# A change to a kernel

A Trainium2 kernel in Tile. Each change is traced through the code before it is run; then its result is given, and at the end why.

## The inputs

From the reference program:

~~~python
D_MODEL = 1024
BATCH = 1
SEQ = 2048
DEPTH = 1
N_META = 16
GRID_W = 64
HEAD_DIM = 64
N_Q_HEADS = 8
N_KV_HEADS = 2
GQA_GROUP = N_Q_HEADS // N_KV_HEADS
ATTN_WIDTH = N_Q_HEADS * HEAD_DIM
KV_WIDTH = N_KV_HEADS * HEAD_DIM
FOURIER_GROUPS = 8
FOURIER_GROUP_DIM = 64
FOURIER_WIDTH = FOURIER_GROUPS * FOURIER_GROUP_DIM
MIX_WIDTH = FOURIER_WIDTH + ATTN_WIDTH
IN_WIDTH = 2 * FOURIER_WIDTH + ATTN_WIDTH + 2 * KV_WIDTH + ATTN_WIDTH
SPLIT_POINTS = (FOURIER_WIDTH, 2 * FOURIER_WIDTH, 2 * FOURIER_WIDTH + ATTN_WIDTH,
                2 * FOURIER_WIDTH + ATTN_WIDTH + KV_WIDTH,
                2 * FOURIER_WIDTH + ATTN_WIDTH + 2 * KV_WIDTH)
Q_BLOCK = 128
ROPE_THETA = 10000.0
AXIS_ROT_DIM = HEAD_DIM // 2
AXIS_N_FREQ = AXIS_ROT_DIM // 2
EPS = 1e-6
CHUNK = 64
QBLK = 128
P_DIM = 256
MLA_HEADS = 8
Q_LORA = 256
KV_LORA = 128
NOPE_D = 64
ROPE_D = 32
V_D = 64
ML_HEADS = 4
ML_HD = 128
ML_W = ML_HEADS * ML_HD
CONV_K = 4
MIX_W = MLA_HEADS * V_D + ML_W
TOP_K = 2
def setup_inputs(seed=0):
    out = dict(first_inputs(seed))
    for name, value in second_inputs(seed + 1).items():
        if name != "x":
            out[name + "_2"] = value
    return out
def setup_inputs(seed=0):
    import zlib
    import numpy as np
    out = dict(_drawn_inputs(seed))
    spreads = {}
    factors = {'b_fmix': 3.063,
     'q_norm_g': 8.0,
     'k_norm_g': 8.0,
     'q_norm_g_2': 5.097,
     'kv_norm_g_2': 4.708,
     'b_igate_2': 64.0,
     'ml_skip_2': 12.637,
     'b_router_group_2': 55.755,
     'b_router_expert_2': 23.401,
     'norm_ple_g_2': 38.911,
     'conv_b_2': 6.967,
     'mh_norm_g_2': 6.497,
     'norm_ffn_g_2': 3.478}
    for name, (base, spread) in spreads.items():
        noise = np.random.default_rng([zlib.crc32(name.encode()), seed]).standard_normal(out[name].shape)
        drawn = base * np.exp(spread * noise) if base else spread * noise
        out[name] = __import__('jax').numpy.asarray(drawn.astype(out[name].dtype))
    for name, factor in factors.items():
        out[name] = (out[name] * factor).astype(out[name].dtype)
    return out
~~~

## The kernel

This version passes the check below. Parts that the changes do not touch are left out, as marked.

~~~python
import itertools
import math
from contextlib import ExitStack
import numpy as np
import concourse.bass as bass
import concourse.tile as tile
from concourse import mybir
from concourse.masks import make_identity
F32 = mybir.dt.float32
F32R = mybir.dt.float32r
BF = mybir.dt.bfloat16
I32 = mybir.dt.int32
AF = mybir.ActivationFunctionType
ALU = mybir.AluOpType
AX = mybir.AxisListType
PSUM = bass.MemoryType.PSUM
EPS = 1e-6
S = 2048
NM = 16
L = S + NM
D = 1024
class Env:
# ... lines 23 to 34 left out
    def scratch(self, name, shape):
        if name not in self.d:
            self.d[name] = self.nc.dram_tensor("scr_" + name, list(shape), F32, kind="Internal").ap()
        return self.d[name]
    def constants(self, pool):
# ... lines 40 to 44 left out
        self.ones = pool.tile([128, 64], F32, name="ones")
        nc.gpsimd.memset(self.ones, 1.0)
# ... lines 47 to 52 left out
def split(e, hi, lo, src, scale=None, eng=None):
    nc = e.nc
    if scale is None:
        nc.scalar.activation(hi, src, AF.Copy)
        (eng or nc.vector).tensor_tensor(lo, src, f32(hi), op=ALU.subtract)
    else:
        nc.scalar.activation(hi, src, AF.Copy, scale=scale)
# ... lines 60 to 65 left out
def rstd_pow(e, ssq, n):
    nc = e.nc
    nc.vector.tensor_scalar(ssq, ssq, 1.0 / n, EPS, op0=ALU.mult, op1=ALU.add)
    nc.gpsimd.tensor_tensor(ssq, ssq, e.mhalf[:ssq.shape[0], :ssq.shape[1]], op=ALU.pow)
def rstd(e, pool, ssq, n):
    nc = e.nc
    v = pool.tile(list(ssq.shape), F32, name="rs_v")
    r = pool.tile(list(ssq.shape), F32, name="rs_r")
    nc.vector.tensor_scalar(v, ssq, 1.0 / n, EPS, op0=ALU.mult, op1=ALU.add)
    nc.vector.reciprocal(ssq, v)
    nc.scalar.activation(r, ssq, AF.Sqrt)
    nc.vector.tensor_mul(v, v, r)
    nc.vector.tensor_mul(v, v, r)
    nc.vector.tensor_scalar(v, v, -0.5, 1.5, op0=ALU.mult, op1=ALU.add)
# ... lines 80 to 86 stand in the diff
POOL_Z = range(17)
def phase_a(e, beside):
    nc, tc, d = e.nc, e.tc, e.d
    FIN = e.scratch("FIN", [L, 512])
    FG = e.scratch("FG", [512, S])
    AG = e.scratch("AG", [512, S])
    QT = e.scratch("QT", [512, S])
    KT = e.scratch("KT", [128, L])
    V = e.scratch("V", [L, 128])
    w_in = d["w_in"][0]
    x = d["x"][0]
    with ExitStack() as st:
# ... lines 99 to 101 left out
        ld = pool("a_ld", 2)
# ... lines 103 to 106 left out
        ut.append(early.enter_context(e.pool("a_u1", 1)))
        wk = early.enter_context(e.pool("a_wk", 2))
# ... lines 109 to 115 left out
        chunks = [("fin", 0, 512), ("kv", 1536, 256), ("q", 1024, 512), ("fg", 512, 512), ("ag", 1792, 512)]
        U = {}
        pend = []
        budget = iter(range(HEAD))
        mhi = cst.tile([128, 8, 16], F32R, name="mhi")
        mlo = cst.tile([128, 8, 16], F32R, name="mlo")
        def prep(t):
            n = NM if t == 16 else 128
# ... lines 124 to 145 left out
        def qk_post(name, p, t, n, r0):
# ... lines 147 to 151 left out
            nc.vector.reduce_sum(ss[:n, :nh], sq[:n, :nh], axis=AX.X)
# ... lines 153 to 157 left out
            if t != 16:
                cs = ld.tile([128, 2, 64], F32, name="cs")
                nc.sync.dma_start(cs, d["rope1"][r0:r0 + 128])
                t1 = wk.tile([128, 8, 64], F32, name="t1", bufs=3)
                t2 = wk.tile([128, 8, 64], F32, name="t2", bufs=1)
                nc.vector.tensor_mul(t1[:, :nh], qn[:, :nh], cs[:, 0:1, :].to_broadcast([128, nh, 64]))
# ... lines 164 to 169 left out
                nc.vector.tensor_add(t1[:, :nh], t1[:, :nh], t2[:, :nh])
                src = t1
            pend.append((name, src, nh, n, r0))
        def qk_store():
            name, src, nh, n, r0 = pend.pop(0)
# ... lines 175 to 179 left out
            nc.scalar.activation(qt[:, :nh // 2, :n], pp[:, :nh // 2, :n], AF.Copy)
# ... lines 181 to 186 left out
        for half in range(2):
            toks = list(range(8 * half, 8 * half + 8)) + ([16] if half == 0 else [])
            for ci, (name, c0, cn) in enumerate(chunks):
                whi = wp.tile([128, 8, 512], F32R, name="whi")
                wlo = wp.tile([128, 8, 512], F32R, name="wlo")
                for k in range(8):
                    ws = ld.tile([128, 512], F32, name="ws", bufs=3)
                    nc.sync.dma_start(ws[:, :cn], w_in[k * 128:(k + 1) * 128, c0:c0 + cn])
                    split(e, whi[:, k, :cn], wlo[:, k, :cn], ws[:, :cn], gcol[:, k:k + 1])
                if name in ("fin", "kv", "q"):
                    for i, t in enumerate(toks):
                        n = NM if t == 16 else 128
# ... lines 199 to 213 left out
                        if name == "fin":
                            ev = ev_.tile([128, 512], F32, name="ev")
                            nc.vector.tensor_copy(ev[:n], p[:n])
                            l0 = 0 if t == 16 else NM + t * 128
                            nc.sync.dma_start(FIN[l0:l0 + n, :], ev[:n])
                            continue
                        if name == "kv":
                            vv = wk.tile([128, 128], F32, name="vv")
                            nc.scalar.activation(vv[:n], p[:n, 128:256], AF.Copy)
# ... lines 223 to 228 left out
                else:
                    dst = FG if name == "fg" else AG
                    for m in range(4):
                        for q in range(2 * half, 2 * half + 2):
                            if half == 0 and name == "ag" and q == 0:
# ... lines 234 to 247 left out
def rope1_table():
# ... lines 249 to 253 left out
    ang = np.concatenate([row[:, None] * fr, col[:, None] * fr], axis=-1)
    c, s = np.cos(ang.astype(np.float64)), np.sin(ang.astype(np.float64))
    t = np.stack([np.repeat(c, 2, axis=1), np.stack([-s, s], axis=-1).reshape(S, 64)], axis=1)
    return t.astype(np.float32)
def fourier_tables():
# ... lines 259 to 261 left out
    for a in range(24):
        for j in range(2):
            l = 2 * a + j + 48 * l2
            for k2 in range(22):
                ang = tau * ((k2 * l) % L) / L
# ... lines 267 to 278 left out
    nrm = 1.0 / math.sqrt(L * 64)
# ... lines 280 to 285 left out
def fourier(e, psum, side):
    nc, d = e.nc, e.d
    FIN = e.scratch("FIN", [L, 512])
# ... lines 289 to 291 left out
    with ExitStack() as st:
# ... lines 293 to 304 left out
        with e.pool("b_1", 2, side=side) as wk:
            m1 = wk.tile([86, 24, 88], F32, name="m1", bufs=1)
            nc.sync.dma_start(m1, d["dft1"])
            for a in range(24):
# ... lines 309 to 315 left out
                nc.scalar.activation(y, p[:88], AF.Copy)
# ... lines 317 to 324 left out
        wk = pool("b_2", 2)
        for c in range(4):
            fr = wk.tile([128, 2, 48, 43], F32, name="fr", bufs=1)
            y2 = wk.tile([96, 22, 128], F32, name="y2", bufs=1)
            nc.sync.dma_start(y2, YD.rearrange("k r c -> r k c")[:, :, c * 128:(c + 1) * 128])
            for k2 in range(22):
                nq = 2 if k2 == 0 else 4
                p = psum()[:, :192].rearrange("p (q k) -> p q k", q=4)
                nc.tensor.matmul(p[:, :nq, :], y2[:, k2], m2[:, :nq * 48], start=True, stop=True)
                nc.scalar.activation(fr[:, :, :, k2], p[:, 0:2, :], AF.Copy)
                if k2:
                    nc.vector.tensor_copy(fr[:, :, :, 43 - k2], p[:, 2:4, :])
# ... lines 337 to 343 stand in the diff
                    nc.tensor.matmul(p, ab[:, r, c, :], frf[:, r, NM + q * 512:NM + (q + 1) * 512], start=r == 0, stop=r == 1)
                o = wk.tile([128, 512], F32, name="o")
                nc.vector.scalar_tensor_tensor(o, p, bf[:, c:c + 1], fg, op0=ALU.add, op1=ALU.mult)
                nc.sync.dma_start(MIXT[c * 128:(c + 1) * 128, q * 512:(q + 1) * 512], o)
                yield
def phase_c(e, side):
    nc, tc, d = e.nc, e.tc, e.d
    AG = e.scratch("AG", [512, S])
    QT = e.scratch("QT", [512, S])
    KT = e.scratch("KT", [128, L])
    V = e.scratch("V", [L, 128])
# ... lines 355 to 360 stand in the diff
        near = lambda n, b, **k: st.enter_context(e.pool(n, b, side=other, **k))
        far = lambda n, b, **k: st.enter_context(e.pool(n, b, side=side, **k))
        qp = [far("c_q0", 1)]
        kp = [far("c_k0", 1)]
        ld = far("c_ld", 1)
        hd = far("c_hd", 3)
        pmx = far("c_pmx", 2, space=PSUM)
        K = {}
        Q = {}
        def load_kv(g):
            kh = kp[g].tile([128, L], F32R, name="kh")
            kl = kp[g].tile([65, L], F32R, name="kl")
            for half in range(2):
                kf = ld.tile([128, L // 2], F32, name="kf")
                c = slice(half * (L // 2), (half + 1) * (L // 2))
                for r in range(2):
                    nc.sync.dma_start(kf[r * 64:(r + 1) * 64], KT[g * 64:(g + 1) * 64, c])
                nc.scalar.activation(kh[:, c], kf, AF.Copy)
                nc.vector.tensor_sub(kl[0:64, c], kf[0:64], f32(kh[0:64, c]))
            nc.vector.tensor_copy(kl[64:65, :].rearrange("p (a b) -> p a b", b=48), e.ones[64:65, None, :48].to_broadcast([1, 43, 48]))
            vf = ld.tile([128, 17, 64], F32, name="vf")
            nc.sync.dma_start(vf[:, :16, :], V[:S, g * 64:(g + 1) * 64].rearrange("(t p) c -> p t c", p=128))
            nc.sync.dma_start(vf[:NM, 16, :], V[S:L, g * 64:(g + 1) * 64])
            vv = kp[g].tile([128, 17, 128], F32R, name="vv")
            for p, sl in ((128, slice(0, 16)), (NM, slice(16, 17))):
                split(e, vv[:p, sl, :64], vv[:p, sl, 64:], vf[:p, sl])
# ... lines 387 to 393 stand in the diff
            t2 = q.tile([65, QB], F32R, name="t2")
            nc.scalar.activation(t1[0:64], qf, AF.Copy)
            nc.scalar.activation(t2[0:64], qf, AF.Copy)
            nc.vector.tensor_sub(t1[64:128], qf, f32(t1[0:64]))
            ag = q.tile([64, QB], F32, name="ag")
# ... lines 399 to 414 stand in the diff
            nc.vector.reduce_max(m, mx, axis=AX.X)
            return m
        def max_turn(u, m):
            t2 = Q[u][1]
            p = pmx.tile([128, 512], F32, name="pmx")
            nc.tensor.transpose(p[:8, :128], m, e.ident)
            nm = hd.tile([8, 128], F32R, name="nm")
            nc.vector.tensor_scalar(nm, p[:8, :128], -1.0, None, op0=ALU.mult)
            nc.gpsimd.dma_start(t2[64:65, :].rearrange("p (a b) -> p a b", b=128), nm)
        NU = 8 * NB
# ... lines 425 to 431 stand in the diff
        yield
        qp.append(far("c_q1", 1))
        beside = fourier(e, lambda: pmx.tile([128, 512], F32, name="pmx"), side)
        kp.append(near("c_k1", 1))
        qp.append(near("c_q2", 1))
        wk = near("c_wk", 3)
        pss = near("c_ps", 2, space=PSUM)
        po = near("c_po", 2, space=PSUM)
        load_q(1)
        P, A, Z = {}, {}, {}
        def scores(u, i):
            kh, kl, vv = K[u // NB // 4]
            t1, t2, ag, mx = Q[u]
            k0, n = KTS[i]
            p = pss.tile([128, QB], F32, name="ps")
            for j in range(QB // 512):
                c = slice(j * 512, (j + 1) * 512)
# ... lines 449 to 455 stand in the diff
            ph = wk.tile([128, QB], F32R, name="ph", bufs=4)
            pl = wk.tile([128, QB], F32R, name="pl", bufs=4)
# ... lines 458 to 464 stand in the diff
            n = KTS[i][1]
            ph, pl = P.pop((u, i))
            if i == 0:
                A[u] = [po.tile([128, 512], F32, name="acc") for j in range(QB // 512)]
            for j in range(QB // 512):
                if j:
                    between()
                c = slice(j * 512, (j + 1) * 512)
                if i:
                    nc.tensor.matmul(A[u][j][:64], vv[:n, i, :64], pl[:n, c], start=False, stop=False)
                nc.tensor.matmul(A[u][j], vv[:n, i], ph[:n, c], start=i == 0, stop=i == 16)
                if i == 0:
                    nc.tensor.matmul(A[u][j][:64], vv[:n, i, :64], pl[:n, c], start=False, stop=False)
            if i == 16:
                finish(u)
        def finish(u):
            h, b = divmod(u, NB)
            ag = Q[u][2]
            z = Z.pop(u)
            o = wk.tile([64, QB], F32, name="o", bufs=OB)
            for j, acc in enumerate(A.pop(u)):
# ... lines 486 to 499 stand in the diff
        todo = []
        turn = None
        def next_max(i):
            nonlocal turn
            if todo:
                max_step(*todo.pop(0))
                if not todo:
                    turn = i + 1, u + 1, max_done(u + 1)
        for n, (u, i) in enumerate(steps):
            if i == 8 and u + 2 < NU:
                if (u + 2) // NB // 4 not in K:
# ... lines 511 to 521 stand in the diff
            next_max(i)
            if i >= 13 or i % 4 == 3:
                next(beside, None)
                if i >= 14:
                    next(beside, None)
        for n in range(len(steps) - LAG, len(steps)):
            values(*steps[n], lambda: None)
        for _ in beside:
            pass
def load_split(*args, **kw):
    g = split_steps(*args, **kw)
    w = next(g)
# ... lines 534 to 559 left out
def project_out(e, MIX, w, res, g, name, post, early):
    nc, tc, d = e.nc, e.tc, e.d
    with ExitStack() as st:
# ... lines 563 to 566 left out
        ld = pool("ld", 2)
# ... lines 568 to 572 left out
        def load(t):
            mf = ld.tile([128, 8, 128], F32, name="mf")
            nc.sync.dma_start(mf, MIX.rearrange("(k p) s -> p k s", p=128)[:, :, t * 128:(t + 1) * 128])
            M[t] = mf
        def halve(t):
            mh = mp[t > 0].tile([128, 8, 128], F32R, name="mh")
            ml = mp[t > 0].tile([128, 8, 128], F32R, name="ml")
            split(e, mh, ml, M.pop(t))
            return mh, ml
        W = []
        for j in range(2):
            W.append(load_split(e, wp, stage, w, 1024, 512, f"w{j}", c0=j * 512))
# ... lines 585 to 593 left out
        mp.append(pool("m1", 2))
# ... lines 595 to 598 left out
        nc.sync.dma_start(gb, bcast_row(g, 128, D))
        run = post(wk2, sm, pt, gb)
        for t in range(16):
# ... lines 602 to 611 left out
            y = y_.pop() if y_ else op.tile([128, D], F32, name="y")
# ... lines 613 to 631 left out
def phase_e(e, then):
# ... lines 633 to 642 left out
    with ExitStack() as st:
        pool = lambda n, b, **k: st.enter_context(e.pool(n, b, **k))
        cst = pool("e_cst", 1)
        ld = pool("e_ld", 3)
        ut = pool("e_ut", 2)
        wk = pool("e_wk", 2)
# ... lines 649 to 656 left out
        nc.sync.dma_start(gq[:, :256], bcast_row(d["q_norm_g_2"], 128, 256))
        nc.sync.dma_start(gq[:, 256:], bcast_row(d["kv_norm_g_2"], 128, 128))
# ... lines 659 to 661 left out
        for k in range(8):
            ws = ld.tile([128, 512], F32, name="ws")
# ... lines 664 to 667 left out
        fh, fl = load_split(e, wp, ld, w_in, 1024, 1024, "f", gcol, 416)
# ... lines 669 to 677 left out
        def prep(g):
            hi = ut.tile([128, 8, GB], F32R, name="uhi")
            lo = ut.tile([128, 8, GB], F32R, name="ulo")
            for i in range(GB // 128):
                t = g * (GB // 128) + i
                xt = ld.tile([128, D], F32, name="xt", bufs=2)
# ... lines 684 to 698 left out
        def tm_store():
            t, cn = pend.pop(0)
# ... lines 701 to 712 left out
        for g in range(NG):
# ... lines 714 to 717 left out
            hi, lo = U.pop(g)
            for i in range(GB // 128):
# ... lines 720 to 737 left out
                pend.append((t, cn))
# ... lines 739 to 744 left out
            for m in range(8):
# ... lines 746 to 750 left out
                if m < 4:
# ... lines 752 to 754 left out
                    for k in range(1, 4):
                        nc.vector.scalar_tensor_tensor(ev, xm[:, m, k:k + GB], taps[:, m, k:k + 1], ev, op0=ALU.mult, op1=ALU.add)
# ... lines 757 to 766 left out
def phase_r(e):
# ... lines 768 to 773 left out
    with tc.tile_pool(name="r", bufs=1) as sb:
# ... lines 775 to 782 left out
        nc.vector.tensor_scalar(n, a, 1.0 / (2 * math.pi), 12582912.0, op0=ALU.mult, op1=ALU.add)
        nc.vector.tensor_scalar(n, n, 12582912.0, None, op0=ALU.subtract)
        for c in (c1, c2, c3):
            nc.vector.scalar_tensor_tensor(a, n, -c, a, op0=ALU.mult, op1=ALU.add)
        o = sb.tile([128, 3, 256], F32, name="o")
        nc.vector.tensor_scalar(n, a, -1.0, math.pi, op0=ALU.mult, op1=ALU.add)
        nc.vector.tensor_tensor(o[:, 0], a, n, op=ALU.min)
        nc.vector.tensor_scalar(n, a, -1.0, -math.pi, op0=ALU.mult, op1=ALU.add)
# ... lines 791 to 794 left out
        nc.vector.tensor_scalar(a, a, math.pi / 2, None, op0=ALU.add)
# ... lines 796 to 799 left out
def phase_f(e, then):
# ... lines 801 to 812 left out
    with ExitStack() as st:
# ... lines 814 to 817 left out
        X = {}
        def load(g):
# ... lines 820 to 826 left out
            X[g] = xh, xl
# ... lines 828 to 851 left out
        xp.append(pool("f_x1", 1))
        ld = pool("f_ld", 2)
        wk = pool("f_wk", 2)
        ps = pool("f_ps", 6, space=PSUM)
        e.stage = ld
        for g in range(S // GB):
            c = slice(g * GB, (g + 1) * GB)
            cs = ld.tile([128, 2, GB], F32, name="cs")
            for i, T in enumerate((CT, ST)):
                nc.sync.dma_start(cs[:, i, :], bass.AP(tensor=T.tensor, offset=T.offset + g * GB, ap=[[0, 4], [S, 32], [1, GB]]))
            kr = ld.tile([64, GB], F32, name="kr")
            nc.sync.dma_start(kr, KRW[:, c])
            xh, xl = X.pop(g)
# ... lines 865 to 869 left out
            nc.gpsimd.tensor_tensor(ko[:, 0], ko[:, 0], ko[:, 1], op=ALU.add)
# ... lines 871 to 876 left out
            def put(o, p, i):
                if i % 2:
                    nc.scalar.activation(o, p, AF.Copy)
# ... lines 880 to 887 left out
            for m in range(2):
# ... lines 889 to 892 left out
                nc.gpsimd.tensor_tensor(r[:, m], r[:, m], t, op=ALU.add)
# ... lines 894 to 909 left out
def phase_g(e, then):
# ... lines 911 to 917 left out
    QB = 512
    NB = S // QB
    NU = 8 * NB
    NK = QB // 128
    RD2 = e.scratch("RD2", [NU, QB])
    SC = 1.0 / math.sqrt(96.0)
    with ExitStack() as st:
# ... lines 925 to 936 left out
        nc.vector.tensor_copy(kc[32:33, :].rearrange("p (a b) -> p a b", b=64), e.ones[32:33, None, :].to_broadcast([1, 32, 64]))
        K, Q, P, A = {}, {}, {}, {}
        KS = [[cst.tile([128, S], F32R, name=n + str(i)) for n in ("ka", "kb")] for i in range(2)]
        def load_k(h, c, ld):
            ka, kb = KS[h % 2]
            n = c.stop - c.start
            kf = ld.tile([128, 1024 if ld is not e.stage else QB], F32, name="kf")[:, :n]
            nc.sync.dma_start(kf[0:64], KNT[h * 64:(h + 1) * 64, c])
            if h == 0:
                for r in range(2):
                    nc.sync.dma_start(kf[64 + r * 32:96 + r * 32], KRT[:, c])
                nc.scalar.activation(ka[:, c], kf, AF.Copy)
                nc.vector.tensor_sub(kc[0:32, c], kf[64:96], f32(ka[64:96, c]))
                nc.gpsimd.dma_start(KS[1][0][64:128, c], ka[64:128, c])
            else:
                nc.scalar.activation(ka[0:64, c], kf[0:64], AF.Copy)
            nc.vector.tensor_sub(kb[64:128, c], kf[0:64], f32(ka[0:64, c]))
            nc.gpsimd.dma_start(kb[0:64, c], ka[0:64, c])
        def load_v(h, c, ld):
            if h not in K:
                vh = kp.tile([128, 16, 66], F32R, name="vh")
                vl = kp.tile([128, 16, 66], F32R, name="vl")
                nc.vector.tensor_copy(vh[:, :, 64:65], e.ones[:, None, :1].to_broadcast([128, 16, 1]))
# ... lines 960 to 963 left out
            vf = ld.tile([128, 16 if ld is not e.stage else NK, 64], F32, name="vf")[:, :n]
            nc.sync.dma_start(vf, V2[c.start * 128:c.stop * 128, h * 64:(h + 1) * 64].rearrange("(t p) c -> p t c", p=128))
            split(e, vh[:, c, :64], vl[:, c, :64], vf)
        def load_kv(h):
            for q in range(2):
                load_k(h, slice(q * 1024, (q + 1) * 1024), ld)
            load_v(h, slice(0, 16), ld)
        def load_q(u, ld):
            h, b = divmod(u, NB)
            c = slice(b * QB, (b + 1) * QB)
            qf = ld.tile([128, QB], F32, name="qf", bufs=2)
            nc.sync.dma_start(qf[0:64], QNT[h * 64:(h + 1) * 64, c])
            nc.sync.dma_start(qf[64:96], QRT[h * 32:(h + 1) * 32, c])
            t1 = qp.tile([128, QB], F32R, name="t1")
            t2 = qp.tile([128, QB], F32R, name="t2")
            t3 = qp.tile([33, QB], F32R, name="t3")
            nc.scalar.activation(t1[0:96], qf[0:96], AF.Copy)
            nc.scalar.activation(t2[64:128], qf[0:64], AF.Copy)
            nc.gpsimd.tensor_tensor(t2[0:64], qf[0:64], f32(t1[0:64]), op=ALU.subtract)
            nc.gpsimd.dma_start(t3[0:32], t1[64:96])
            nc.vector.tensor_sub(t1[96:128], qf[64:96], f32(t1[64:96]))
            Q[u] = (t1, t2, t3, sm.tile([128, NK, 4], F32, name="mx"))
        def load_first(b, ld):
            load_k(0, slice(b * QB, (b + 1) * QB), ld)
            load_q(b, ld)
            load_v(0, slice(b * NK, (b + 1) * NK), ld)
        for b in range(NB - 1):
# ... lines 991 to 993 left out
        wk = pool("g_wk", 6)
# ... lines 995 to 999 left out
        ld = top("g_ld", 1)
        def max_steps(u):
            b = u % NB
# ... lines 1003 to 1007 left out
        def max_step(u, s):
            i, k0, n, last = s
            ka = K[u // NB][0]
            t1, t2, t3, mx = Q[u]
            p = pmx.tile([128, 512], F32, name="pmx")
            nc.tensor.matmul(p[:, :n], t1[:, i * 128:(i + 1) * 128], ka[:, k0:k0 + n], start=True, stop=not last)
            if last:
                nc.tensor.matmul(p[:, n - 64:n], early, neg, start=False, stop=True)
            nc.vector.reduce_max(mx[:, i, k0 // 512:k0 // 512 + 1], p[:, :n], axis=AX.X)
        def max_done(u):
            t1, t2, t3, mx = Q[u]
            b = u % NB
            m = sm.tile([128, NK], F32, name="m")
            nc.vector.reduce_max(m, mx[:, :, :b + 1], axis=AX.X)
            return m
        def max_turn(u, m):
            t3 = Q[u][2]
            p = pmx.tile([128, 512], F32, name="pmx")
            nc.tensor.transpose(p[:NK, :128], m, e.ident)
            nm = sm.tile([NK, 128], F32R, name="nm")
            nc.vector.tensor_scalar(nm, p[:NK, :128], -1.0, None, op0=ALU.mult)
            nc.gpsimd.dma_start(t3[32:33, :].rearrange("p (a b) -> p a b", b=128), nm)
        def scores(u, i):
            ka, kb, vh, vl = K[u // NB]
            t1, t2, t3, mx = Q[u]
            c0 = first_col(u, i)
            k = slice(i * 128, (i + 1) * 128)
            diag = i * 128 >= (u % NB) * QB
            p = pss.tile([128, QB], F32, name="ps")
            nc.tensor.matmul(p[:, c0:], ka[:, k], t1[:, c0:], start=True, stop=False)
# ... lines 1038 to 1045 left out
            nc.scalar.activation(ph[:, c0:], pe[:, c0:], AF.Copy)
            (nc.gpsimd if i % 4 == 1 else nc.vector).tensor_tensor(pl[:, c0:], pe[:, c0:], f32(ph[:, c0:]), op=ALU.subtract)
            P[u, i] = (ph, pl)
        def first_col(u, i):
            return max(0, i * 128 - (u % NB) * QB)
        def nkt(u):
            return NK * (u % NB + 1)
        def values(u, i):
            ka, kb, vh, vl = K[u // NB]
            ph, pl = P.pop((u, i))
            if i == 0:
                A[u] = po.tile([65, QB], F32, name="acc")
            c0 = first_col(u, i)
            mm3(e, A[u][:, c0:], (vh[:, i, :65], vl[:, i, :65]), (ph[:, c0:], pl[:, c0:]), i == 0, i == nkt(u) - 1)
            if i == nkt(u) - 1:
                finish(u)
        def finish(u):
            h, b = divmod(u, NB)
            o = wk.tile([65, QB], F32, name="o", bufs=2)
            nc.scalar.activation(o, A.pop(u), AF.Copy)
            rr = sm.tile([16, QB // 16], F32, name="rr")
            nc.sync.dma_start(rr, o[64:65, :].rearrange("p (a b) -> p a b", a=16))
            nc.vector.reciprocal(rr, rr)
            nc.sync.dma_start(RD2[u].rearrange("(a b) -> a b", a=16), rr)
            rc = wk.tile([64, QB], F32, name="rc", bufs=1)
            nc.sync.dma_start(rc, bcast_row(RD2[u], 64, QB))
            nc.gpsimd.tensor_tensor(o[0:64], o[0:64], rc, op=ALU.mult)
            nc.sync.dma_start(MIX2[h * 64:(h + 1) * 64, b * QB:(b + 1) * QB], o[0:64])
        LAG = 4
        LEAD = 22
        REST = 20
        steps = [(u, i) for u in range(NU) for i in range(nkt(u))]
        queue = [(u, s) for u in range(NU) for s in max_steps(u)]
        beside = mlstm(e, top, lambda: pmx.tile([128, 512], F32, name="pmx"), len(steps) + LEAD - REST)
        turns = []
        def next_max(n):
            u, s = queue.pop(0)
            if u not in Q:
                if u // NB not in K:
                    load_kv(u // NB)
                load_q(u, ld)
            max_step(u, s)
            if not queue or queue[0][0] != u:
                turns.append((n + 2, u, max_done(u)))
        for n in range(-LEAD, len(steps) + LAG):
            if n == 6 - LEAD:
                load_first(NB - 1, ld)
            if 0 <= n < len(steps):
                scores(*steps[n])
            if 0 <= n - LAG:
                values(*steps[n - LAG])
            if queue:
                next_max(n)
            if turns and n >= turns[0][0]:
                max_turn(*turns.pop(0)[1:])
            if beside and next(beside, True):
                beside = None
            if not beside and not queue and not turns and then:
# ... lines 1104 to 1106 left out
CL = 128
NC = S // CL
def gates(e, pool):
# ... lines 1110 to 1117 left out
    fg = sb.tile([64, CL], F32, name="fg")
    gb = sb.tile([64, 2], F32, name="gb")
    nc.sync.dma_start(ig, GT[0:4].rearrange("h (c t) -> (h c) t", t=CL))
    nc.sync.dma_start(fg, GT[4:8].rearrange("h (c t) -> (h c) t", t=CL))
# ... lines 1122 to 1128 left out
    V.tensor_scalar(ig, ig, gb[:, 0:1], None, op0=ALU.add)
    V.tensor_scalar(fg, fg, gb[:, 1:2], None, op0=ALU.add)
    V.tensor_scalar(y, fg, -1.0, None, op0=ALU.mult)
    V.tensor_tensor(y, fg, y, op=ALU.min)
    nc.scalar.activation(a, y, AF.Exp)
    V.tensor_scalar(z, a, 2.0, None, op0=ALU.add)
    V.reciprocal(z, z)
    V.tensor_mul(z, z, a)
    V.tensor_mul(y, z, z)
    V.tensor_scalar(a, y, 1.0 / 17, 1.0 / 15, op0=ALU.mult, op1=ALU.add)
    for k in (13, 11, 9, 7, 5, 3, 1):
        V.tensor_mul(a, a, y)
        V.tensor_scalar(a, a, 1.0 / k, None, op0=ALU.add)
    V.scalar_tensor_tensor(a, a, -2.0, z, op0=ALU.mult, op1=ALU.mult)
    V.scalar_tensor_tensor(fg, fg, 0.0, a, op0=ALU.min, op1=ALU.add)
# ... lines 1144 to 1147 left out
    V.tensor_tensor_scan(b, one, fg, 0.0, op0=ALU.mult, op1=ALU.add)
    V.tensor_sub(a, ig, b)
    cm = sb.tile([64, CL], F32, name="cm")
    V.tensor_tensor_scan(cm, zero, a, -3e38, op0=ALU.add, op1=ALU.max)
# ... lines 1152 to 1157 left out
    V.tensor_tensor_scan(m4[:, 1:], r4[:, 0], r4[:, 1], 0.0, op0=ALU.max, op1=ALU.add)
# ... lines 1159 to 1179 left out
    nc.sync.dma_start(e.dcol, bcast_row(DC, 128, 64))
# ... lines 1181 to 1184 left out
def mlstm(e, pool, psum, steps):
# ... lines 1186 to 1195 left out
    wk = pool("h_wk", 2)
# ... lines 1197 to 1212 left out
    R = {}
# ... lines 1214 to 1225 left out
    def decay(x):
        ci, h0 = x
        xc, xm, negm, wint = R[x]
        nc.gpsimd.tensor_tensor(negm, negm, mask[:, None, :].to_broadcast([128, 2, CL]), op=ALU.add)
# ... lines 1230 to 1234 left out
    def project(x):
# ... lines 1236 to 1242 left out
        nc.scalar.activation(qs, p[:, 0], AF.Copy)
        ks = wk.tile([128, 2, CL], F32, name="ks")
        nc.scalar.activation(ks, p[:, 1], AF.Copy)
# ... lines 1246 to 1248 left out
    def turn(x):
# ... lines 1250 to 1258 left out
        nc.scalar.activation(v1[:, :, :128], p[:, 0], AF.Copy)
# ... lines 1260 to 1271 left out
    def combine(x):
# ... lines 1273 to 1285 left out
        V.reciprocal(den, den)
        R[x] = (xc, v1, kw, pn, den)
    def divide(x):
# ... lines 1289 to 1291 left out
        for i in range(2):
            nc.scalar.activation(hm[:, i], pn[:, i, :128], AF.Copy, scale=den[:, i:i + 1], accum_out=mu[:, i:i + 1])
        R[x] = (xc, v1, kw, hm, mu)
    def update(x):
        ci, h0 = x
        xc, v1, kw, hm, mu = R[x]
        if ci + 1 < NC:
# ... lines 1299 to 1301 left out
            for i in range(2):
                h = h0 + i
                V.scalar_tensor_tensor(state[h], state[h], e.dcol[:, h * NC + ci:h * NC + ci + 1], pu[:, i], op0=ALU.mult, op1=ALU.add)
        R[x] = (xc, hm, mu)
    def spread(x):
# ... lines 1307 to 1312 left out
        V.tensor_scalar(var, var, 1.0 / CL, EPS, op0=ALU.mult, op1=ALU.add)
        nc.gpsimd.tensor_tensor(var, var, e.mhalf[:, :2], op=ALU.pow)
        R[x] = (xc, hm, mu, var)
    def norm(x):
        ci, h0 = x
        xc, hm, mu, var = R[x]
        for i in range(2):
            V.tensor_scalar(hm[:, i], hm[:, i], mu[:, i:i + 1], var[:, i:i + 1], op0=ALU.add, op1=ALU.mult)
        zs = xp.tile([128, 2, CL], F32, name="zs", bufs=2)
        nc.sync.dma_start(zs, ZS[h0 * 128:(h0 + 2) * 128].rearrange("(h p) s -> p h s", p=128)[:, :, ci * CL:(ci + 1) * CL])
        R[x] = (xc, hm, zs)
    def gate(x):
        ci, h0 = x
        xc, hm, zs = R.pop(x)
# ... lines 1327 to 1330 left out
        for i in range(2):
            h = h0 + i
            nc.gpsimd.tensor_scalar(o[:, i], xc[:, i], taps[:, h, 1:2], None, op0=ALU.mult)
            V.scalar_tensor_tensor(o[:, i], p[:, 0, i], taps[:, h, 0:1], o[:, i], op0=ALU.mult, op1=ALU.add)
        nc.gpsimd.tensor_tensor(o, o, zs, op=ALU.mult)
        r = slice(512 + h0 * 128, 512 + (h0 + 2) * 128)
        nc.sync.dma_start(MIX2[r].rearrange("(h p) s -> p h s", p=128)[:, :, ci * CL:(ci + 1) * CL], o)
    stages = (load, decay, project, turn, weigh, combine, divide, update, spread, norm, gate)
    after = (0, 3, 6, 8, 10, 12, 13, 14, 15, 17, 19)
    items = [(ci, h0) for ci in range(NC) for h0 in (0, 2)]
    plan = {}
    for k, x in enumerate(items):
        for f, a in zip(stages, after):
            plan.setdefault(k * (steps - 21) // len(items) + a, []).append((f, x))
# ... lines 1345 to 1348 left out
def phase_i(e, route, then):
# ... lines 1350 to 1356 left out
    def post(wk, sm, pt, gb):
# ... lines 1358 to 1368 left out
        def turn(t):
            if t % 2 == 0:
                HT[0] = [wk.tile([128, 8, 256], F32R, name="hT" + n, bufs=1) for n in "hl"]
            h = HH.pop(t)
# ... lines 1373 to 1379 left out
        def logits(t):
# ... lines 1381 to 1388 left out
            nc.scalar.activation(lg, p[64:100], AF.Copy)
            V.scalar_tensor_tensor(lg, p[:36], rb, lg, op0=ALU.add, op1=ALU.add)
            nc.sync.dma_start(LG[:, t * 128:(t + 2) * 128], lg)
        def run(t, r, y):
# ... lines 1393 to 1401 left out
            if t > 0:
                turn(t - 1)
# ... lines 1404 to 1411 left out
def phase_j(e, keep):
# ... lines 1413 to 1426 left out
    with ExitStack() as st:
        pool = lambda n, b, **k: st.enter_context(e.pool(n, b, **k))
        sb = pool("j_sb", 1)
        wk = pool("j_wk", 4)
# ... lines 1431 to 1447 left out
        def first_max(x, n, name):
            m = f(name + "m", T)
            V.reduce_max(m, x, axis=AX.X)
# ... lines 1451 to 1456 left out
            V.tensor_reduce(i, q, axis=AX.X, op=ALU.min)
            V.tensor_scalar(i, i, float(n), None, op0=ALU.add)
# ... lines 1459 to 1468 left out
        for half in range(2):
# ... lines 1470 to 1483 left out
            V.reduce_sum(gs, gx, axis=AX.X)
            V.reciprocal(gs, gs)
# ... lines 1486 to 1494 left out
            V.scalar_tensor_tensor(ein, o1, -3e38, ein, op0=ALU.mult, op1=ALU.add)
# ... lines 1496 to 1500 left out
            V.tensor_scalar(m1, ex, 1.0, None, op0=ALU.add)
            V.reciprocal(m1, m1)
# ... lines 1503 to 1505 left out
            for s, i in enumerate((i1, i2)):
                V.scalar_tensor_tensor(e.eid[:, ht, s], gi, 8.0, i, op0=ALU.mult, op1=ALU.add)
# ... lines 1508 to 1523 left out
            V.reduce_sum(e.rank[:, ht], pr, axis=AX.X)
# ... lines 1525 to 1527 left out
            for n in range(2 * T):
                t, s = divmod(n, 2)
# ... lines 1530 to 1542 left out
def embed(e, tiles, side, late=None):
    nc, d = e.nc, e.d
    PP = e.scratch("PP", [S, D])
    with ExitStack() as st:
# ... lines 1547 to 1549 left out
        wk = pool("m_wk", 2)
        X = {}
        if late:
            wq, xq = late
            load = lambda t: X.__setitem__(t, xq[:, t - tiles.start])
        else:
            ld = pool("m_ld", 3)
            def load(t):
                X[t] = ld.tile([128, 256], F32, name="x")
                nc.sync.dma_start(X[t], d["p_2"][0, 0, t * 128:(t + 1) * 128, :])
# ... lines 1560 to 1573 left out
        def turn(t):
            x = X.pop(t)
# ... lines 1576 to 1582 left out
        x = turn(tiles[0])
        for t in tiles:
            if t + 3 in tiles:
                load(t + 3)
            (h, l), x = x, turn(t + 1) if t + 1 in tiles else None
            y = wk.tile([128, D], F32, name="y")
            for j in range(2):
# ... lines 1590 to 1593 left out
                nc.scalar.activation(y[:, o], q, AF.Copy)
            nc.sync.dma_start(PP[t * 128:(t + 1) * 128, :], y)
            yield
def list_indices(e, sb, v, tok, dst):
# ... lines 1598 to 1602 left out
    V.scalar_tensor_tensor(a, v[:, :, 0], 64.0, v[:, :, 1], op0=ALU.mult, op1=ALU.add)
    V.tensor_scalar(z, a, 0.0, 8192.0, op0=ALU.is_equal, op1=ALU.mult)
    V.tensor_scalar(a, a, -1.0, None, op0=ALU.add)
# ... lines 1606 to 1611 left out
def phase_k(e, last):
# ... lines 1613 to 1615 left out
    RG = next(last)
    with ExitStack() as st:
# ... lines 1618 to 1622 left out
        W, WD = ([[p.tile([128, k, c], F32R, name=n + h + str(i)) for h in "hl"] for i, p in enumerate(ps)]
                 for n, k, c, ps in (("g", 8, 512, slots), ("d", 2, 1024, slots[1:] * 2)))
        RD = [std.tile([128, 4, 512], F32, name=f"sd{i}") for i in range(2)]
# ... lines 1626 to 1629 left out
        py = pool("k_py", 2, space=PSUM)
# ... lines 1631 to 1654 left out
        def gather(tok, xr):
            nc.gpsimd.indirect_dma_start(out=xr, out_offset=None, in_=HF, in_offset=bass.IndirectOffsetOnAxis(ap=tok, axis=0))
        def scatter(y, dst):
            nc.gpsimd.indirect_dma_start(out=Y, out_offset=bass.IndirectOffsetOnAxis(ap=dst, axis=0), in_=y, in_offset=None,
                                         bounds_check=2 * S - 1, oob_is_err=False)
        def turn(xr, hi, lo):
# ... lines 1661 to 1668 left out
        def turn1(xr, x):
            turn(xr, lambda j: x[0][:, 4 * j:4 * j + 4], lambda j: x[1][:, 4 * j:4 * j + 4])
# ... lines 1671 to 1693 left out
        def hidden2(w, x2, i):
# ... lines 1695 to 1698 left out
            nc.scalar.activation(t, g[64:128], AF.Copy)
# ... lines 1700 to 1711 left out
        def out_b(w, a, dst):
            yp = py.tile([128, D], F32, name="py")
# ... lines 1714 to 1718 left out
            nc.scalar.activation(y[:, :512], yp[:, :512], AF.Copy)
# ... lines 1720 to 1728 left out
        def out2_b(w, a, dst):
            yp = py.tile([128, D], F32, name="py")
# ... lines 1731 to 1735 left out
            nc.scalar.activation(y, yp[64:128], AF.Copy)
# ... lines 1737 to 1742 left out
        for x in range(2):
            for i in range(2):
                load_in(x, RG[x], i)
            load_down(x, RD[x])
        all_of(split_in(W[0], RG[0], 2))
        all_of(split_down(WD[0], RD[0], 2))
        X, x2 = {0: tiles1()}, xp.tile([128, 8, 2, 2, 64], F32R, name="x2", bufs=1)
# ... lines 1750 to 1756 left out
        turn1(XR[0], X[0])
# ... lines 1758 to 1764 left out
        nc.vector.tensor_scalar(nf[:, :32], e.cnt[0:1, :], 63.0, None, op0=ALU.add)
        nc.vector.reduce_max(nf[:, 32:33], nf[:, :32], axis=AX.X)
        nc.vector.tensor_scalar(nf[:, 33:], e.cnt[0:1, :], 127.0, None, op0=ALU.add)
# ... lines 1768 to 1770 left out
        with tc.If(most > 1):
            with tc.For_i(0, 32) as x:
                n = nc.values_load(nb[0:1, bass.ds(x, 1)], min_val=0, max_val=17)
                with tc.For_i(1, n) as j:
# ... lines 1775 to 1778 left out
                    nc.vector.tensor_scalar(xj[:, 1:2], xj[:, 1:2], -128.0, -64.0, op0=ALU.mult, op1=ALU.add)
                    rj = sb.tile([128, 32], F32, name="rj")
                    nc.vector.tensor_scalar(rj, e.rank.rearrange("p t s -> p (t s)"), xj[:, 1:2], None, op0=ALU.add)
# ... lines 1782 to 1810 left out
        def block(x, second):
            y = (x + 1) % 2
            steps = split_in(W[y], RG[y], x + 3) if x < 31 else iter(())
            parts = lambda n: [next(steps, None) for _ in range(n)]
# ... lines 1815 to 1821 left out
            def beside(k):
                if k == TURN and x < 31:
                    turn1(XR[(x + 1) % 2], X[x + 1])
                    rows(x + 3)
                if k == OUT2 and second:
                    a2.append(out2_a(sg2))
# ... lines 1828 to 1831 left out
            hidden(W[x % 2], X[x], SG[x], beside)
# ... lines 1833 to 1835 left out
            if x < 31:
                all_of(split_down(WD[y], RD[y], x + 3))
# ... lines 1838 to 1841 left out
        for x in range(32):
            if x < 31:
                X[x + 1] = tiles1()
# ... lines 1845 to 1854 left out
def phase_l(e, tiles):
# ... lines 1856 to 1861 left out
    with ExitStack() as st:
# ... lines 1863 to 1876 left out
        nc.sync.dma_start(gb, bcast_row(d["final_norm_g_2"], 128, D))
# ... lines 1878 to 1888 left out
        ld = pool("l_ld", 2)
        wk = pool("l_wk", 2)
# ... lines 1891 to 1893 left out
        def head(t):
            r = slice(t * 128, (t + 1) * 128)
            x = XT.pop(t, None)
            if x is None:
                x = ld.tile([128, D], F32, name="x", bufs=4)
                (nc.gpsimd if t < 4 else nc.sync).dma_start(x, X2[r, :])
            yy = ld.tile([128, 2, D], F32, name="yy")
            for s in range(2):
                nc.gpsimd.dma_start(yy[:, s], Y.rearrange("(s two) c -> two s c", two=2)[s, r])
            for s in range(2):
                nc.vector.scalar_tensor_tensor(x, yy[:, s], wt[:, t, s:s + 1], x, op0=ALU.mult, op1=ALU.add)
# ... lines 1905 to 1909 left out
        def turn(t, j):
# ... lines 1911 to 1921 left out
        for j in range(2):
            turn(0, j)
        for t in range(16):
            r = slice(t * 128, (t + 1) * 128)
            hh, hl = HT.pop(t)
            x, rs = XT.pop(t)
            pp = ld.tile([128, D], F32, name="pp")
            (nc.gpsimd if t < 2 else nc.sync).dma_start(pp, PP[r, :])
            pg = pm.tile([128, D], F32, name="pg", bufs=2)
            for j in range(2):
                if t + 1 < 16:
                    turn(t + 1, j)
# ... lines 1934 to 2011 left out
~~~

## The check

Each version is built for the chip and then run in the instruction-level simulator with its race detector on. The run must end, and the outputs must be finite and agree with the reference within bounds. A version can fail by a data race, a semaphore race, a deadlock, NaN or inf, wrong values, a read of memory that it has not written, or a refusal by the build. The simulator fills memory that was never written with NaN and refuses most reads of bytes that still belong to an earlier tile. Tile gives a tile its slot at its first write; tiles of one tag take their slots in the order in which the code first writes them, while other ready work may be reordered; a deadlock over slots is found when the kernel is built.

## Change 1, to the kernel above

~~~diff
--- before.py
+++ after.py
@@ -80,7 +80,8 @@
     nc.vector.tensor_mul(ssq, r, v)
 def bcast_row(ap, p, n):
     return bass.AP(tensor=ap.tensor, offset=ap.offset, ap=[[0, p], [1, n]])
-HEAD = 42
+HEAD = 35
+MAX3 = (1,)
 PEB = 3
 OB = 1
 POOL_L = ()
@@ -337,7 +338,7 @@
                 yield
             frf = fr.rearrange("p r a b -> p r (a b)")
             for q in range(4):
-                fg = wk.tile([128, 512], F32, name="fg")
+                fg = wk.tile([128, 512], F32, name="fg", bufs=1)
                 nc.sync.dma_start(fg, FG[c * 128:(c + 1) * 128, q * 512:(q + 1) * 512])
                 p = psum()
                 for r in range(2):
@@ -355,6 +356,7 @@
     MIXT = e.scratch("MIXT", [1024, S])
     QB = 1024
     NB = S // QB
+    RD = e.scratch("RD", [8 * NB, QB])
     KTS = [(i * 128, 128) for i in range(16)] + [(S, NM)]
     with ExitStack() as st:
         other = "left" if side == "right" else "right"
@@ -387,7 +389,7 @@
             K[g] = (kh, kl, vv)
         def load_q(u):
             h, b = divmod(u, NB)
-            qf = ld.tile([64, QB], F32, name="qf", bufs=2)
+            qf = ld.tile([64, QB], F32, name="qf")
             nc.sync.dma_start(qf, QT[h * 64:(h + 1) * 64, b * QB:(b + 1) * QB])
             q = qp[u % 3]
             t1 = q.tile([128, QB], F32R, name="t1")
@@ -399,16 +401,18 @@
             nc.sync.dma_start(ag, AG[h * 64:(h + 1) * 64, b * QB:(b + 1) * QB])
             Q[u] = (t1, t2, ag, hd.tile([128, 8, 5], F32, name="mx"))
         def max_step(u, s):
-            i, j = divmod(s, 5)
             kh = K[u // NB // 4][0]
             t1, t2, ag, mx = Q[u]
             p = pmx.tile([128, 512], F32, name="pmx")
-            if j < 4:
+            if s < 32:
+                i, j = divmod(s, 4)
                 nc.tensor.matmul(p, t1[:, i * 128:(i + 1) * 128], kh[:, j * 512:(j + 1) * 512], start=True, stop=True)
                 nc.vector.reduce_max(mx[:, i, j:j + 1], p, axis=AX.X)
             else:
-                nc.tensor.matmul(p[:, :NM], t1[:, i * 128:(i + 1) * 128], kh[:, S:L], start=True, stop=True)
-                nc.vector.reduce_max(mx[:, i, j:j + 1], p[:, :NM], axis=AX.X)
+                p = p[:, :8 * NM].rearrange("p (i n) -> p i n", i=8)
+                for i in range(8):
+                    nc.tensor.matmul(p[:, i], t1[:, i * 128:(i + 1) * 128], kh[:, S:L], start=True, stop=True)
+                nc.vector.reduce_max(mx[:, :, 4], p, axis=AX.X)
         def max_done(u):
             t1, t2, ag, mx = Q[u]
             m = hd.tile([128, 8], F32, name="m")
@@ -425,7 +429,7 @@
         load_kv(0)
         load_q(0)
         yield
-        for s in range(40):
+        for s in range(33):
             max_step(0, s)
             yield
         max_turn(0, max_done(0))
@@ -449,7 +453,8 @@
                 nc.tensor.matmul(p[:n, c], kh[:, k0:k0 + n], t1[:, c], start=True, stop=False)
                 nc.tensor.matmul(p[:n, c], kl[:, k0:k0 + n], t2[:, c], start=False, stop=True)
             if i == 0:
-                pe = Z[u] = wk.tile([128, QB], F32, name="z", bufs=2)
+                pe = wk.tile([128, QB], F32, name="z", bufs=2)
+                Z[u] = pe
             else:
                 pe = wk.tile([128, QB], F32, name="pe", bufs=PEB)
             nc.scalar.activation(pe[:n], p[:n], AF.Exp, scale=0.125)
@@ -458,7 +463,8 @@
             nc.scalar.activation(ph[:n], pe[:n], AF.Copy)
             (nc.gpsimd if i in POOL_L else nc.vector).tensor_tensor(pl[:n], pe[:n], f32(ph[:n]), op=ALU.subtract)
             if i:
-                (nc.gpsimd if i in POOL_Z else nc.vector).tensor_tensor(Z[u][:n], Z[u][:n], pe[:n], op=ALU.add)
+                z = Z[u][:n]
+                (nc.gpsimd if i in POOL_Z else nc.vector).tensor_tensor(z, z, pe[:n], op=ALU.add)
             P[u, i] = (ph, pl)
         def values(u, i, between):
             vv = K[u // NB // 4][2]
@@ -486,14 +492,20 @@
                 c = slice(j * 512, (j + 1) * 512)
                 nc.scalar.activation(o[:, c], acc[64:128], AF.Copy)
                 nc.vector.tensor_add(o[:, c], acc[:64], o[:, c])
+            rr = hd.tile([16, QB // 16], F32, name="rr", bufs=2)
+            zs = wk.tile([1, QB], F32, name="zs", bufs=1)
             for j in range(QB // 512):
                 c = slice(j * 512, (j + 1) * 512)
                 p = pmx.tile([128, 512], F32, name="pmx")
-                nc.tensor.matmul(p[:64], e.ones[:, :64], z[:, c], start=True, stop=True)
-                rc = wk.tile([64, 512], F32, name="rc", bufs=2)
-                nc.vector.reciprocal(rc, p[:64])
-                nc.gpsimd.tensor_tensor(ag[:, c], ag[:, c], rc, op=ALU.mult)
-            nc.gpsimd.tensor_tensor(o, o, ag, op=ALU.mult)
+                nc.tensor.matmul(p[:1], e.ones[:, :1], z[:, c], start=True, stop=True)
+                nc.scalar.activation(zs[:, c], p[:1], AF.Copy)
+            nc.sync.dma_start(rr, zs.rearrange("p (a b) -> p a b", a=16))
+            nc.vector.reciprocal(rr, rr)
+            nc.sync.dma_start(RD[u].rearrange("(a b) -> a b", a=16), rr)
+            rc = wk.tile([64, QB], F32, name="rc", bufs=1)
+            nc.sync.dma_start(rc, bcast_row(RD[u], 64, QB))
+            nc.gpsimd.tensor_tensor(rc, rc, ag, op=ALU.mult)
+            nc.gpsimd.tensor_tensor(o, o, rc, op=ALU.mult)
             nc.sync.dma_start(MIXT[512 + h * 64:512 + (h + 1) * 64, b * QB:(b + 1) * QB], o)
         LAG = 3
         steps = [(u, i) for u in range(NU) for i in range(17)]
@@ -511,11 +523,11 @@
                     load_kv((u + 2) // NB // 4)
                 load_q(u + 2)
             if i == 0 and u + 1 < NU:
-                todo += [(u + 1, s) for s in range(40)]
+                todo += [(u + 1, s) for s in range(33)]
             scores(u, i)
             next_max(i)
             if n >= LAG:
-                values(*steps[n - LAG], lambda: next_max(i))
+                values(*steps[n - LAG], lambda: next_max(i) if i in MAX3 else None)
             if turn and i == turn[0]:
                 max_turn(*turn[1:])
                 turn = None
~~~

### Trace

1. The hunks in order.
- `HEAD` goes 42 to 35, the length of `budget` in `phase_a`; `MAX3 = (1,)` is new.
- `fourier`: tag `fg` in `b_2` gets `bufs=1`.
- New DRAM scratch `RD`, shape [16, 1024].
- `qf` in `c_ld` drops to the pool's one slot.
- `max_step`: 32 steps over (i, j), then one step of eight matmuls into a `pmx` bank viewed [128, 8, 16], reduced into `mx[:, :, 4]`.
- First loop: 33 steps instead of 40.
- `scores`: `Z[u] = pe` is split over two lines, and `z = Z[u][:n]` is named.
- `finish`: new `rr` [16, 64] in `c_hd`, `zs` [1, 1024] and `rc` [64, 1024] in `c_wk`, a one-column ones matmul, a round trip through `RD[u]`.
- Main loop: `todo` gets 33 entries, and `between` calls `next_max` only when `i` is 1.

2. Does `todo` drain in time? NB = 2, NU = 16, and each unit has 17 steps. The printed body calls `next_max(i)` twice directly per step, once after `scores` and once after the `turn` test. `between` fires once per `values` call, at j = 1.
The old code popped 2 at i = 0..2 and then 3 per step for u = 0, so 40 was reached at i = 14. For later units it was reached at i = 13. That agrees with a kernel that passes.
New code, u ≥ 1: i = 0 pops 2, i = 1 pops 3 (total 5), and each later step pops 2, so the total after step i is 5 + 2(i − 1). It is 31 after i = 14, 32 at the first call of i = 15 and 33 at the last call of i = 15. Then `turn = (16, u + 1, m)`, and at i = 16 `if turn and i == turn[0]` runs `max_turn(u + 1)`. For u = 14 this is the last such turn. For u = 15 nothing is queued.

3. The same count for u = 0. Here n = i, and `values` runs only under `if n >= LAG`, with LAG = 3. At i = 1, n = 1, so the extra pop does not happen. The total after step i is 2(i + 1): 32 after i = 15. The 33rd pop is the first `next_max(16)`. It empties `todo` and sets `turn = i + 1, u + 1, max_done(u + 1)`, which is (17, 1, m).
The test at i = 16 compares 16 with 17 and fails. In unit 1, i runs 0..16 and never equals 17. At i = 15 of unit 1, `turn` is overwritten with (16, 2, m). So `max_turn(1, ...)` is never emitted.

4. What is lost with it? `max_turn` holds the only write of the bias row: `nc.gpsimd.dma_start(t2[64:65, :]..., nm)`. `load_q` writes only `t2[0:64]`. At n = 17, `scores(1, 0)` issues `matmul(p[:n, c], kl[:, k0:k0 + n], t2[:, c], start=False, stop=True)`, which contracts over all 65 partitions. It therefore reads partition 64 of unit 1's `t2`.
That tile comes from `qp[1]`, pool `c_q1`, and is the first `t2` there, so no earlier unit filled that row. `phase_c` is started beside `phase_a`, which is paced by `budget`, and the pools of other work have used SBUF before this point. The bytes are either an earlier tile's, which the simulator refuses to read, or NaN fill. In both cases the first event is a read of bytes this tile never wrote. The placement of `c_q1` is in lines left out.

5. `HEAD`. Before `qp.append`, `phase_c` yields 1 + 40 + 1 = 42 times in the old code and 1 + 33 + 1 = 35 in the new one. The constant matches the count. The consumer of `budget` is in lines left out.

6. New `max_step`. For s = 0, 17 and 31, (i, j) is (0, 0), (4, 1) and (7, 3), so `mx[:, 0..7, 0..3]` is covered. At s = 32, eight matmuls each write 16 columns, 128 fp32 in all, within one bank.
Each has `start=True`. The Trainium skill, "PSUM — Partial Sum Buffer", states that such a matmul clears the written-bits of the bank but leaves the data. None of the eight accumulates, so the earlier groups of columns survive. `reduce_max(mx[:, :, 4], p)` reduces the innermost 16 and gives [128, 8]. All five columns of `mx` are written before `max_done`.

7. `fg` and `qf` with one slot. `fg` for q + 1 waits for the `scalar_tensor_tensor` that reads `fg` for q. That read depends on a `pmx` tile and `frf`, none of them downstream of the next `fg` load. `qf` is read by two activations and one `tensor_sub` inside the same `load_q`, and those come earlier in program order than the next `dma_start(qf, ...)`. No cycle forms in either place.

8. `finish`. `matmul(p[:1], e.ones[:, :1], z[:, c])` contracts 128 partitions into one row of 512 columns, in fp32 on both sides, within one bank. ScalarE may read PSUM, and it copies the row into `zs[:, c]`. Both halves, columns 0..511 and 512..1023, are written before `dma_start(rr, zs...)`.
The source view splits the 1024 elements of partition 0 into 16 × 64, with the later dimensions staying inside the row. `RD[u]` is written from `rr` and then read by `bcast_row(RD[u], 64, QB)`. Tile orders the read after the write as a dependency on that tensor, and each u has its own row of the 16. The GpSimd products touch only `rc`, `ag` and `o`, all in SBUF and all starting at partition 0. The result o · (1/z) · ag is the same product as before.

9. Space per partition. `rc` stays at 4 KiB (2 × 2 KiB before, 1 × 4 KiB now). `zs` adds 4 KiB and `rr` adds 2 × 256 B. `qf` frees 4 KiB and `fg` frees 2 KiB, a net decrease overall. The rewrite of `Z[u]` changes no instruction.

10. Weighing. The slots, banks and the new `finish` path close on the lines quoted. The riskiest of them, the `RD[u]` read, follows its write. The one fault is certain on every schedule because it is fixed at trace time: unit 0 loses the extra pop to `n >= LAG`, `turn[0]` becomes 17, and `t2[64:65]` of unit 1 has no writer. The first `scores(1, 0)` matmul on `t2` should be stopped as a read of unwritten or foreign bytes.

Verdict before the run: it reads memory that it has not written, or goes out of bounds (chance of passing: 3 in 100).

### Result

The version read memory that it had not written, or went out of bounds.

~~~text
RuntimeError: Attempt to read data for sbuf tensor t2_4419 (id: 589) accessed memory that's potentially conflicting with
  - uhi_365 (line 138, 
~~~

## Trying a fix

Steps 3 and 4 hold. `t2_4419` matches unit 1's `t2`, whose row 64 `max_turn` never wrote; its bytes were last those of `uhi_365`, allocated at line 138. The message is cut there. The extra pop must fall at `i >= LAG`, so that unit 0 gets it too.

~~~diff
--- before.py
+++ after.py
@@ -82,5 +82,5 @@
     return bass.AP(tensor=ap.tensor, offset=ap.offset, ap=[[0, p], [1, n]])
 HEAD = 35
-MAX3 = (1,)
+MAX3 = (3,)
 PEB = 3
 OB = 1
~~~

At i = 3, `values` runs in every unit, unit 0 included. The total is 9 after i = 3, 31 after i = 14 and 33 after i = 15, so `turn[0]` is 16 and `max_turn` precedes the next unit's scores. No tile or slot is added. What remains is a fault in the new `finish` or the left-out pacing that the first stop hid; none shows in the printed lines. Chance of passing: 88 in 100.

The patched version passed the check.

The run confirms that every later unit's bias row is written before its scores, and that `HEAD`, the single-slot tiles and the new `finish` pass with it; no hunk was tested alone, and the patched version was not run on a chip. The patch cures the fault and gives up only the extra pop at i = 1, now at i = 3. The message does not name the unit, so unit 1 is inferred. `i == turn[0]` remains exact: a later drain would lose a turn again.

## Why change 1 failed

The rule comes from the code: the only printed writer of `t2[64:65]` is the DMA in `max_turn`, which for every unit after unit 0 is emitted only under `if turn and i == turn[0]`. The trigger must therefore be at most 16.

The kernel before the change had the same equality test. It was protected by three pops per step from i = 3, which emptied `todo` at i = 14 even in unit 0.

A chip would be harmed too. Stale bytes would replace the negated maximum against the ones of `kl[64:65]`, so `AF.Exp` loses its shift and likely overflows (not run).

The trace in hindsight. Step 3 decided the case, and its counts hold. Step 4 left open an earlier tile's bytes or NaN fill; the message settles it as an earlier tile's.

Step 4 rested on left-out lines for the placement of `c_q1`, and step 5 for the consumer of `budget`. Step 8 asserted that Tile orders the `RD[u]` read after its write. The patched version keeps those lines, `HEAD = 35` and the single-slot `fg` and `qf`, and its pass settles them together, for the simulator only. No second fault showed.

To carry over. When a change alters how fast a work list drains and a follow-up step fires on equality with a loop index, count the pops separately for the first unit, where lag guards skip calls. Check that the trigger index lies in the loop's range and comes before the first read of what that step writes.
